# A change to a kernel

A Trainium2 kernel in raw Bass. Each change is traced through the code before it is run; then its result is given, and at the end why.

## The inputs

From the reference program:

~~~python
D_MODEL = 1024
BATCH = 1
SEQ = 128
DEPTH = 2
DEC_BATCH = 1
DEC_SEQ = 128
PAST_LEN = 128
GRID_W = 64
N_EVEN = (DEPTH + 1) // 2
N_ODD = DEPTH // 2
HEAD_DIM = 64
NAT_HEADS = 8
NAT_WIN_H = 8
NAT_WIN_W = 16
DIFF_HEADS = 4
NAT_WIDTH = NAT_HEADS * HEAD_DIM
DIFF_WIDTH = DIFF_HEADS * 2 * HEAD_DIM
EVEN_IN = 3 * NAT_WIDTH + 3 * DIFF_WIDTH
EVEN_OUT = NAT_WIDTH + DIFF_WIDTH
ROPE_THETA = 10000.0
Q_BLOCK = 128
DN_HEADS = 8
DN_DK = 128
DN_DV = 128
DN_QK_WIDTH = DN_HEADS * DN_DK
DN_WIDTH = DN_HEADS * DN_DV
DN_CONV_CH = 2 * DN_QK_WIDTH + DN_WIDTH
DN_CONV = 3
DN_CHUNK = 64
ODD_IN = DN_CONV_CH + 4 * DN_HEADS + DN_WIDTH
N_EXPERTS = 16
N_GROUPS = 4
EXPERTS_PER_GROUP = N_EXPERTS // N_GROUPS
TOP_K = 2
EXPERT_FF = 512
ALPHA = (2 * DEPTH) ** 0.25
BETA = (8 * DEPTH) ** -0.25
EPS = 1e-5
kernel_name = 'nat_diffattn_deltanet_moe_diffusion_step'
F32 = jnp.float32
~~~

The reference program's inputs, by name, type and shape:

~~~text
x_prompt: float32 [1, 128, 1024]
x_sample: float32 [1, 128, 1024]
cache_nat_k: float32 [1, 1, 128, 8, 64]
cache_nat_v: float32 [1, 1, 128, 8, 64]
cache_diff_k: float32 [1, 1, 128, 4, 2, 64]
cache_diff_v: float32 [1, 1, 128, 4, 128]
state_delta: float32 [1, 1, 2, 8, 128, 128]
c: float32 [1, 1024]
c_ctx: float32 [1024]
w_in_even: float32 [1, 1024, 3072]
w_out_even: float32 [1, 1024, 1024]
nat_bias: float32 [1, 8, 15, 31]
diff_lam: float32 [1, 4, 64]
diff_subln: float32 [1, 128]
w_in_odd: float32 [1, 1024, 4128]
conv_odd: float32 [1, 3, 3072]
a_log_odd: float32 [1, 2, 8]
dt_bias_odd: float32 [1, 2, 8]
onorm_odd: float32 [1, 128]
w_out_odd: float32 [1, 1024, 1024]
ada_w: float32 [2, 1024, 6144]
ada_b: float32 [2, 6144]
ln_g: float32 [2, 2, 1024]
ln_b: float32 [2, 2, 1024]
router_w: float32 [1024, 16]
router_b: float32 [16]
moe_wg: float32 [2, 16, 1024, 512]
moe_wu: float32 [2, 16, 1024, 512]
moe_wd: float32 [2, 16, 512, 1024]
~~~

## The kernel

This version passes the check below. Parts that the changes do not touch are left out, as marked.

~~~python
from contextlib import ExitStack
import math
import concourse.bass as bass
from concourse import mybir
P = 128
D = 1024
KC = D // P
T = 256
SLOT = 4096
RING = 6
DEPTH = 2
N_EXP = 16
# ... lines 13 to 23 left out
def full_cap(r):
    return T if r < 2 else min(T, 2 * T // (r - 1))
# ... lines 26 to 28 left out
SLOTS_PAD = 3 * T
# ... lines 30 to 39 left out
for _n, _w in (("ident", 128), ("mean", 128), ("le", 128), ("gt", 128), ("ge", 128), ("lt", 128),
               ("level", LEVELS * 128), ("half", (LEVELS - 1) * 128), ("iota", 128), ("tile5", 5), ("rank4", 4), ("rank16", 16),
# ... lines 42 to 48 left out
for _n, _w in (("cond", KC * 32), ("fold", 16), ("ada_b", 192), ("ln_g", 4 * 16), ("ln_b", 4 * 16), ("router", KC * 32),
               ("router_b", 16), ("subln", 1), ("onorm", 1), ("conv", 24 * 3), ("a_log", 16),
               ("dt_bias", 16), ("w_ab", KC * 32)):
# ... lines 52 to 54 left out
def build_program(nc, slots, x_t, consts, even_consts, params, nat_kc, nat_vc, diff_kc, diff_vc, nat_bias, lam_in, state0,
                  y_out, nk_out, nv_out, dk_out, dv_out, st_out):
    ctx = ExitStack()
    with ctx:
# ... lines 59 to 61 left out
        res = sb("res", [P, KC, T])
        act_t = sb("act_t", [P, KC, T])
# ... lines 64 to 69 left out
        rstd = sb("rstd", [P, T])[:, :]
        bank = [ctx.enter_context(nc.psum_tensor(f"bank{i}", [P, 512], F32)) for i in range(8)]
        def c_(name):
            a, b = CONST_W[name]
            return cst[:, a:b]
# ... lines 75 to 80 left out
        ident = c_("ident")
        sems = {}
        def S(name):
            if name not in sems:
                sems[name] = ctx.enter_context(nc.semaphore(name))
            return sems[name]
        slot_full = [S(f"slot_full{k}") for k in range(RING)]
        slot_free = [S(f"slot_free{k}") for k in range(RING)]
        mod_v = mod[:, :].rearrange("p (l j c s) -> p l j c s", l=DEPTH, j=6, c=KC)
        def gate_col(l, j, c, s):
            i = ((l * 6 + j) * KC + c) * 2 + s
# ... lines 92 to 144 left out
        xg = ar(KC * SLOTS_PAD, True).rearrange("p (c n) -> p c n", c=KC)
# ... lines 146 to 148 left out
        xe = ar(1024).rearrange("p (b c n) -> p b c n", b=2, c=KC)
# ... lines 150 to 179 left out
        act_flat = act_t[:, :, :].rearrange("p c n -> p (c n)")
        s0 = act_flat.rearrange("p (d h n) -> p d h n", d=2, h=HEADS)
        decay = [f.rearrange("p (u d h n) -> p u d h n", u=2, d=2, h=4) for f in (act_flat, dqkv[:, 0, 1024:3072])]
        def bcast(ap, n):
            return ap.unsqueeze(2).to_broadcast([ap.shape[0], ap.shape[1], n])
# ... lines 185 to 198 left out
        def meet(eng, name):
            meet_n[name] = meet_n.get(name, 0) + 1
            eng.drain().then_inc(S("phase_done"), 1)
            eng.wait_ge(S("phase_done"), 4 * meet_n[name])
# ... lines 203 to 211 left out
        def ada_rows(pe, job, bk, stored=None):
            k, t = at_ring(ADA_SLOTS[job])
            pe.wait_ge(slot_full[k], 16 * (t + 1))
            if job >= 1:
                pe.wait_ge(S("ada_stored"), job if stored is None else stored)
            w = ring[:, k, :].rearrange("p (c n) -> p c n", c=KC)
            for c in range(KC):
                j = c % 4
                last = pe.matmul(bk[32 * j:32 * j + 32, :], p_("cond")[:, 32 * c:32 * c + 32], w[:, c, :],
                                 start=(c < 4), stop=(c >= 4))
            last.then_inc(S("ada_rows"), 1)
        def ada_copy(act, job, bk):
            act.wait_ge(S("ada_rows"), job + 1)
            act.activation(ada_rowbuf[:, job % 2, :], bk[:, :], ACT.Copy).then_inc(S("ada_copied"), 1)
            act.sem_inc(slot_free[at_ring(ADA_SLOTS[job])[0]], 1)
        def ada_columns(pe, job, bk):
            pe.wait_ge(S("ada_copied"), job + 1)
            for m in range(4):
                last = pe.matmul(bk[:, 2 * m:2 * m + 2], ada_rowbuf[:, job % 2, m * P:(m + 1) * P], p_("fold")[:, 0:2],
                                 start=True, stop=True)
            last.then_inc(S("ada_sums"), 1)
        def ada_store(dve, job, bk):
            dve.wait_ge(S("ada_sums"), job + 1)
            sl = slice(8 * job, 8 * job + 8)
            dve.tensor_tensor(mod[:, sl], bk[:, 0:8], p_("ada_b")[:, sl], ALU.add).then_inc(S("ada_stored"), 1)
        def fold_norm(dve, ch, site, l, j):
            sl = slice(site * 16, site * 16 + 16)
            shift, scale = (mod_v[:, l, j + i].rearrange("p c s -> p (c s)") for i in range(2))
            ch.link(dve.tensor_scalar(scale, scale, 1.0, None, ALU.add))
            ch.link(dve.tensor_tensor(mod_g[:, sl], p_("ln_g")[:, sl], scale, ALU.mult))
# ... lines 242 to 271 stand in the diff
            if site % 2:
                log_exp_table(act)
# ... lines 274 to 300 stand in the diff
            if site < 3:
                dve.wait_ge(S("ln_norm"), 2 * site + 2)
                rv = res[:, 0:4, :].rearrange("p c (s n) -> p (c s) n", s=2)
# ... lines 304 to 316 stand in the diff
                                   ln_scaled[:, 64 + i:65 + i], ALU.mult, ALU.add).then_inc(S("res_scaled"), 1)
        def block_count(layer, n):
            return len(FULL) * layer + n + 1
        def last_of_rank(plan, n):
            return n + 1 == len(plan) or plan[n + 1][0][0] != plan[n][-1][0]
        def slot_of(n0, r, m):
            return at_ring(n0, SEQ.index((r, m)))[0]
        def either(eng, layer, signals, body, again=None):
            over = eng.value_load(flags[0:1, 2, 0:1], min_val=0, max_val=T)
            with eng.If(over > 0):
                body(FULL)
            with eng.Else():
                body(LEAN)
                for name in signals:
                    eng.wait_ge(S(name), block_count(layer, len(LEAN) - 1))
                    eng.sem_inc(S(name), len(FULL) - len(LEAN))
                if again:
                    name, done, more = again
                    eng.wait_ge(S(name), done)
                    eng.sem_inc(S(name), more)
        def transposes(pe, bk, srcs):
            for j, src in enumerate(srcs):
                last = pe.transpose(bk[:, j * P:(j + 1) * P], src, ident)
            return last
        def moe_pe(pe, layer, n0):
            L = layer
            for c in range(KC):
                j = c % 4
                last = pe.matmul(bank[1][32 * j:32 * j + 32, 0:T], p_("router")[:, c * 32:c * 32 + 32], act_t[:, c, :],
                                 start=(c < 4), stop=(c >= 4))
# ... lines 347 to 352 stand in the diff
                    pe.wait_ge(S("logits_copied"), L + 1)
                    for s_ in range(2):
# ... lines 355 to 360 stand in the diff
            pe.wait_ge(S("htok_copied"), 4 * (L + 1))
            pe.wait_ge(S("sel_ready"), 4 * L + 2)
            def first_slots():
                for c in range(KC):
                    for s in range(2):
                        last = pe.matmul(bank[2 + c // 4][:, (c % 4) * P:(c % 4 + 1) * P], h_tok[:, s, c * P:(c + 1) * P],
                                         sel[:, s, 0:P], start=(s == 0), stop=(s == 1))
                    if c % 4 == 3:
                        last.then_inc(S("xg_done"), 1)
            def rest_of_slots(base):
                pe.wait_ge(S("sel_ready"), 6 * L + 4)
                for c in range(KC):
                    if c >= 4:
                        pe.wait_ge(S("xg_copied"), base + c - 3)
# ... lines 375 to 381 left out
            def gate_up(parts, x, bk, final):
                wide = 64 // len(parts)
                for m in range(2):
                    ws = []
                    for r, at in parts:
                        k = wait_slot(pe, n0, SEQ.index((r, m)))
                        ws.append(ring[:, k, :].rearrange("p (c n) -> p c n", c=4))
                    for c in range(4):
                        for e, w in enumerate(ws):
# ... lines 391 to 398 left out
            def down(parts):
                wide = 64 // len(parts)
                ws = []
                for r, at in parts:
                    k = wait_slot(pe, n0, SEQ.index((r, 2)))
                    ws.append(ring[:, k, :].rearrange("p (f n) -> p f n", f=FC))
                for f in range(FC):
                    col = (f % 2) * P + (f // 2) * 64
                    for e, w in enumerate(ws):
# ... lines 408 to 412 left out
            def combine(b, first, final):
                for o in range(4):
                    for t in range(2):
                        d = 4 * t + o
                        last = pe.matmul(bank[4 + d // 2][:, (d % 2) * T:(d % 2) * T + T],
# ... lines 418 to 467 left out
        def moe_act(act, ch, layer, n0):
            L = layer
            act.wait_ge(S("logits_t"), L + 1)
            act.activation(logit_t, bank[1][:, 0:T], ACT.Copy).then_inc(S("logits_copied"), 1)
# ... lines 472 to 482 left out
            def rest_of_slots(base):
                for c in range(KC):
# ... lines 485 to 515 left out
        def moe_dve(dve, ch, layer, n0):
            L = layer
            ch.link(dve.memset(xg[:, :, 2 * T + P:SLOTS_PAD], 0.0))
# ... lines 519 to 522 left out
            ch.link(dve.tensor_tensor(biased.rearrange("p (s e) -> p s e", s=2), sv,
                                      p_("router_b").unsqueeze(1).to_broadcast([P, 2, 16]), ALU.add))
# ... lines 525 to 536 left out
            def first_best(dst, src, n, rank, top, tmp):
                sv_ = src.rearrange("p (s n) -> p s n", s=2)
# ... lines 539 to 541 left out
                ch.link(dve.tensor_tensor(tv, tv, rank.unsqueeze(1).to_broadcast([P, 2, n]), ALU.mult))
# ... lines 543 to 546 left out
            first_best(g2, gsc, 4, c_("rank4"), w2[:, 0:2], g8a[:, 0:8])
            in_group = g2.unsqueeze(2).to_broadcast([P, 8, 4])
# ... lines 549 to 553 left out
            first_best(oh1, masked, 16, c_("rank16"), w2[:, 0:2], r_b)
            ch.link(dve.scalar_tensor_tensor(masked, oh1, -3.0 * BIG, masked, ALU.mult, ALU.add))
            first_best(oh2, masked, 16, c_("rank16"), w2[:, 0:2], r_b)
            dve.tensor_tensor(chosen, oh1, oh2, ALU.add).then_inc(S("chosen_ready"), 1)
            dve.wait_ge(S("chosen_ready"), L + 1)
            ch.link(dve.tensor_tensor(r_a, chosen, scores, ALU.mult))
            ch.link(dve.tensor_reduce(w2[:, 2:4], r_a.rearrange("p (s e) -> p s e", s=2), AX, ALU.add))
            ch.link(dve.reciprocal(w2[:, 4:6], w2[:, 2:4]))
            ch.link(dve.tensor_tensor(gates.rearrange("p (s e) -> p s e", s=2), r_a.rearrange("p (s e) -> p s e", s=2),
                                      bcast(w2[:, 4:6], 16), ALU.mult))
            dve.wait_ge(S("rank_done"), L + 1)
            two = bank[1][:, 0:64].rearrange("p (k e) -> p k e", e=16)
            ch.link(dve.tensor_copy(s_first, bank[1][:, 0:32]))
            ch.link(dve.scalar_tensor_tensor(s_first[:, 16:32], two[:, 2], float(D), s_first[:, 16:32], ALU.mult, ALU.add))
            ch.link(dve.scalar_tensor_tensor(s_first, s_first, 1.0, chosen, ALU.add, ALU.mult))
            for s in range(2):
                fixed = s_first[:, 16 * s + FIXED[0]:16 * s + FIXED[1] + 1]
# ... lines 571 to 576 stand in the diff
            def over_k(ap):
                return ap.unsqueeze(2).to_broadcast([P, 16, 16])
            def over_e(ap):
                return ap.unsqueeze(1).to_broadcast([P, 16, 16])
            ch.link(dve.scalar_tensor_tensor(s_key, cnt, 16.0, c_("key16"), ALU.mult, ALU.add))
            ch.link(dve.tensor_tensor(s_le, over_e(s_key), over_k(s_key), ALU.is_le))
            ch.link(dve.tensor_reduce(s_at, s_le, AX, ALU.add))
            ch.link(dve.tensor_tensor(s_perm, over_e(s_at), over_k(c_("rank16")), ALU.is_equal))
            ch.link(dve.tensor_tensor(s_tmp, s_perm, over_e(c_("rank16")), ALU.mult))
            ch.link(dve.tensor_reduce(s_at, s_tmp, AX, ALU.add))
            dve.tensor_scalar(flags[:, 0, :], s_at, -3.0, 48.0, ALU.mult, ALU.add).then_inc(S("turns_ready"), 1)
            ch.link(dve.tensor_tensor(s_tmp, s_perm, over_e(cnt), ALU.mult))
            ch.link(dve.tensor_reduce(s_at, s_tmp, AX, ALU.add))
            ch.link(dve.tensor_tensor(s_at, s_at, c_("cap16"), ALU.subtract))
# ... lines 591 to 603 left out
            ch.link(dve.tensor_tensor(masked.rearrange("p (s e) -> p s e", s=2), s_first.rearrange("p (s e) -> p s e", s=2),
                                      s_off.unsqueeze(1).to_broadcast([P, 2, 16]), ALU.add))
            for k, oh in enumerate((oh1, oh2)):
                ch.link(dve.tensor_tensor(r_b, oh, masked, ALU.mult))
                ch.link(dve.tensor_reduce(place2[:, 2 * k:2 * k + 2], r_b.rearrange("p (s e) -> p s e", s=2), AX, ALU.add))
            ch.link(dve.tensor_tensor(place_t.rearrange("p (k t) -> p k t", t=5), bcast(place2, 5),
                                      c_("tile5").unsqueeze(1).to_broadcast([P, 4, 5]), ALU.subtract))
            def selection(t0, t1, chain):
                n = (t1 - t0) * P
                for s in range(2):
                    for k, dst in enumerate((sel[:, s, t0 * P:t1 * P], eq[:, s, 0:n])):
                        i5 = (2 * k + s) * 5
                        last = dve.tensor_tensor(dst.rearrange("p (t n) -> p t n", n=P),
                                                 c_("iota").unsqueeze(1).to_broadcast([P, t1 - t0, P]),
# ... lines 618 to 623 left out
            for src, dst in ((s_first, rank_r), (gates, gate_r)):
                for s in range(2):
                    ch.post(dve.tensor_tensor(s_two[:, 16 * s:16 * s + 16, :], s_perm, over_e(src[:, 16 * s:16 * s + 16]), ALU.mult))
# ... lines 627 to 629 left out
            if L == 0:
                dve.wait_ge(S("ada_stored"), ADA_MOE0)
# ... lines 632 to 639 left out
            def picks(plan, n):
                wide = 64 // len(plan[n])
                for s in range(2):
                    for e, (r, at) in enumerate(plan[n]):
                        col = 16 * s + r
                        last = dve.tensor_scalar(pick[:, s, :].rearrange("p (b n) -> p b n", n=64)[:, :, wide * e:wide * e + wide],
                                                 c_("iota")[:, at % P:at % P + wide].unsqueeze(1).to_broadcast([P, 2, wide]),
# ... lines 647 to 660 left out
                        picks(plan, n + 1)
                if plan is LEAN:
                    dve.wait_ge(S("sel_ready"), 6 * L + 4)
                    dve.sem_inc(S("sel_ready"), 2)
                    dve.sem_inc(S("full_step"), 2)
            either(dve, L, ("he_ready", "gates_moved", "pick_ready"), experts)
            for b in range(4):
                if b < 2:
                    dve.wait_ge(S("moe_out"), b + 1 + 2 * L)
                dve.wait_ge(S("res_scaled"), 2 * KC * L + 2 * b + 2)
                for o in range(2):
                    for s in range(2):
                        c = 2 * b + o
                        r = res[:, c, s * P:(s + 1) * P]
# ... lines 675 to 681 stand in the diff
            def experts(plan):
                for n, parts in enumerate(plan):
                    if n == 0 or (n == 1 and plan is LEAN):
                        pool.sem_inc(S("xe_ready"), 1)
                        continue
                    wide = 64 // len(parts)
                    if n == 2 or (n == 1 and plan is FULL):
                        pool.wait_ge(S("xg_copied"), 12 * L + (10 if plan is LEAN else 12))
                    for e, (r, j) in enumerate(parts):
                        at = pool.value_load(flags[0:1, 1, r:r + 1], min_val=0, max_val=2 * T + (2 * 64 if plan is LEAN else 0))
                        if n >= 2 and e == 0:
                            pool.wait_ge(S("gu_done"), block_count(L, n - 2))
# ... lines 694 to 699 stand in the diff
                w = ring[:, k, :].rearrange("p (c n) -> p c n", c=KC)
                for b in range(2):
# ... lines 702 to 725 stand in the diff
        def heads4(ap):
            return ap.rearrange("p (h n) -> p h n", h=4)
        def mask4(ap):
            return ap.unsqueeze(1).to_broadcast([P, 4, P])
        def level_mask(name, lv):
            at = lv - 1 if name == "half" else lv
            return mask4(c_(name)[:, at * P:(at + 1) * P])
        def per_head(x, s, d, u):
            i = (s * 2 + d) * 8 + 4 * u
            return bcast(x[:, i:i + 4], P)
        def delta_pe(pe):
            def tr(i):
                pe.wait_ge(S("conv_done"), i + 1)
                if i >= 2:
# ... lines 740 to 743 left out
            for i in range(24):
# ... lines 745 to 747 left out
                w = ring[:, k, :].rearrange("p (c n) -> p c n", c=KC)
                for c in range(KC):
                    last = pe.matmul(bank[i % 3][:, 0:T], w[:, c, (i % 4) * P:(i % 4 + 1) * P], act_t[:, c, :],
                                     start=(c == 0), stop=(c == KC - 1))
                last.then_inc(S("z_done"), 1)
                if i == 20:
                    for s in range(2):
                        for c in range(KC):
                            last = pe.matmul(bank[3][:, s * 32:s * 32 + 32], act_t[:, c, s * P:(s + 1) * P],
                                             p_("w_ab")[:, c * 32:c * 32 + 32], start=(c == 0), stop=(c == KC - 1))
# ... lines 758 to 760 left out
                if i % 4 == 3:
                    ada_rows(pe, ADA_MOE0 + i // 4, bank[6])
                if i % 4 == 1 and i >= 5:
                    ada_columns(pe, ADA_MOE0 + i // 4 - 1, bank[6])
            pe.wait_ge(S("z_copied"), 24)
            for q in range(2):
                k = wait_slot(pe, OIN0, 12 + q)
                w = ring[:, k, :].rearrange("p (c n) -> p c n", c=KC)
                for s in range(2):
# ... lines 770 to 774 left out
                    for c in range(KC):
                        last = pe.matmul(bank[2 * q + s][:, :], act_t[:, c, s * P:(s + 1) * P], w[:, c, :],
                                         start=(c == 0), stop=(c == KC - 1))
                    last.then_inc(S("dg_done"), 1)
                    if q == 0 and s == 1:
                        pe.wait_ge(S("g_ready"), 1)
                        gv = g_tok.rearrange("p (s d h) -> p s d h", s=2, d=2)
                        for i, (m, d) in enumerate((("le", 0), ("ge", 1), ("gt", 0), ("lt", 1))):
                            last = pe.matmul(bank[7][:, i * 16:i * 16 + 16], c_(m), gv[:, :, d, :], start=True, stop=True)
# ... lines 784 to 794 left out
                if q == 0:
                    ada_columns(pe, ADA_ODD - 1, bank[6])
# ... lines 797 to 799 left out
            pe.wait_ge(S("ada_stored"), ADA_ODD)
            for s in range(2):
                for u in range(2):
# ... lines 803 to 807 left out
                    for d, name in enumerate(("LM", "Y")):
                        pe.wait_ge(S(("gm_forward", "gm_backward")[d]), i + 1)
                        pe.matmul(bank[4 * u + d][:, :], c_(DIRS[d][1]), w[name].rearrange("p h n -> p (h n)"),
# ... lines 811 to 851 left out
                for u in range(2):
# ... lines 853 to 858 left out
                    for d, name in enumerate(("LM", "LT")):
# ... lines 860 to 865 left out
                for u in range(2):
# ... lines 867 to 869 left out
                    for j in range(4):
                        for d, name in enumerate(("X", "Y")):
# ... lines 872 to 874 left out
                    if s == 0:
                        pe.wait_ge(S("kd_ready"), u + 1)
                        for d, name in enumerate(("LM", "LT")):
# ... lines 878 to 894 left out
        def delta_act(act, ch):
            ab = ab_raw.rearrange("p (s n) -> p s n", s=2)
            for i in range(24):
# ... lines 898 to 902 left out
                act.activation(zpad[:, i % 3, :, 1:129], bank[i % 3][:, 0:T].rearrange("p (s n) -> p s n", s=2),
# ... lines 904 to 906 left out
                if i % 4 == 0 and i >= 4:
                    ada_copy(act, ADA_MOE0 + i // 4 - 1, bank[6])
# ... lines 909 to 911 left out
                if 4 <= i < 20:
                    act.wait_ge(S("tok_copied"), i - 3)
                    for s in range(2):
                        h = s * 16 + i - 4
                        act.activation(square[:, s, :], dqkv[:, s, (i - 4) * P:(i - 3) * P], ACT.Square,
# ... lines 917 to 923 left out
            ada_copy(act, ADA_ODD - 1, bank[6])
# ... lines 925 to 951 left out
            for i, (dst, d) in enumerate(((ev, 0), (ev, 1), (kv, 0), (kv, 1))):
# ... lines 953 to 980 left out
            for s in range(2):
                for q in range(2):
                    act.wait_ge(S("dot_done"), 2 * s + q + 1)
                    act.activation(act_t[:, 4 * q:4 * q + 4, s * P:(s + 1) * P],
# ... lines 985 to 988 left out
        def delta_pool(pool, ch):
            pool.memset(zpad, 0.0).then_inc(S("pad_zero"), 1)
            def masked_forward(s, u):
                pool.tensor_tensor(sets[u]["LM"], mask4(c_(DIRS[0][0])), per_head(g_tok, s, 0, u), ALU.mult)\
# ... lines 993 to 996 left out
            for s in range(2):
                for u in range(2):
                    pool.wait_ge(S("dt_ready"), 4 * s + 2 * u + 1)
                    pool.tensor_tensor(decay[s][:, u, 0], decay[s][:, u, 0], mask4(c_(DIRS[0][0])), ALU.mult)\
# ... lines 1001 to 1005 left out
                for lv in range(1, LEVELS):
# ... lines 1007 to 1011 left out
                    for u in range(2):
# ... lines 1013 to 1018 left out
                        pool.tensor_tensor(decay[s][:, u, 1], w["XT"], level_mask("half", lv), ALU.mult)\
                            .then_inc(S("xtm_ready"), 1)
                for u in range(2):
                    pool.wait_ge(S("x_summed"), lev(s, LEVELS - 1, u))
                    pool.tensor_tensor(decay[s][:, u, 1], sets[u]["XT"], mask4(c_(DIRS[1][0])), ALU.mult)\
# ... lines 1024 to 1042 left out
        def delta_dve(dve, ch):
            ab = ab_raw.rearrange("p (s n) -> p s n", s=2)
            cw = p_("conv").rearrange("p (i j) -> p i j", j=3)
            def to_tok(i):
                dve.wait_ge(S("tok_done"), i + 1)
                dve.tensor_copy(dqkv[:, :, i * P:(i + 1) * P], bank[4 + i % 2][:, 0:T].rearrange("p (s n) -> p s n", s=2))\
# ... lines 1049 to 1055 left out
            for i in range(24):
# ... lines 1057 to 1065 left out
                if i % 4 == 2 and i >= 6:
                    ada_store(dve, ADA_MOE0 + i // 4 - 1, bank[6])
# ... lines 1068 to 1083 left out
            ch.link(dve.tensor_tensor(xv, ab[:, :, 0:16], p_("dt_bias").unsqueeze(1).to_broadcast([P, 2, 16]), ALU.add))
# ... lines 1085 to 1091 left out
            dve.tensor_tensor(g_tok.rearrange("p (s n) -> p s n", s=2), sp_a.rearrange("p (s n) -> p s n", s=2),
                              negA.unsqueeze(1).to_broadcast([P, 2, 16]), ALU.mult).then_inc(S("g_ready"), 1)
# ... lines 1094 to 1098 left out
            ada_store(dve, ADA_ODD - 1, bank[6])
# ... lines 1100 to 1113 left out
            def masked_backward(s, u):
                dve.tensor_tensor(sets[u]["Y"], mask4(c_(DIRS[1][0])), per_head(g_tok, s, 1, u), ALU.mult)\
                    .then_inc(S("gm_backward"), 1)
            for s in range(2):
# ... lines 1118 to 1120 left out
                for u in range(2):
# ... lines 1122 to 1127 left out
                    ch.link(dve.tensor_tensor(decay[s][:, u, 1], decay[s][:, u, 1], mask4(c_(DIRS[1][0])), ALU.mult))
# ... lines 1129 to 1138 left out
                for u in range(2):
                    dve.wait_ge(S("x0_copied"), 2 * s + u + 1)
                    dve.tensor_tensor(decay[s][:, u, 0], sets[u]["X"], level_mask("half", 1), ALU.mult)\
                        .then_inc(S("xm_ready"), 1)
                for lv in range(1, LEVELS):
                    for u in range(2):
                        w = sets[u]
                        dve.wait_ge(S("dx_done"), lev(s, lv, u))
                        if lv < LEVELS - 1:
                            ch.link(dve.tensor_tensor(w["X"], w["X"], ps(4 * u + 2), ALU.add))
                            dve.tensor_tensor(decay[s][:, u, 0], w["X"], level_mask("half", lv + 1), ALU.mult)\
# ... lines 1150 to 1156 left out
                for u in range(2):
                    dve.wait_ge(S("x_summed"), lev(s, LEVELS - 1, u))
                    dve.tensor_tensor(decay[s][:, u, 0], sets[u]["XT"], mask4(c_(DIRS[0][0])), ALU.mult)\
# ... lines 1160 to 1190 left out
            dve.wait_ge(S("ada_stored"), ADA_ODD)
# ... lines 1192 to 1197 left out
        def _(pe):
            pe.wait_ge(S("params_in"), 16)
            pe.wait_ge(S("cond_ready"), 1)
            for job in range(ADA_FIRST):
                ada_rows(pe, job, bank[6])
                ada_columns(pe, job, bank[6])
            pe.wait_ge(S("ident_in"), 16)
            meet(pe, "pe")
            for n in range(12):
                q, s = n // 2, n % 2
                k = wait_slot(pe, EIN0, 2 * q)
                w = ring[:, k, :].rearrange("p (c n) -> p c n", c=KC)
                if n >= 4:
                    pe.wait_ge(S("proj_copied"), n - 3)
                for c in range(KC):
                    last = pe.matmul(bank[n % 4][:, :], act_t[:, c, s * P:(s + 1) * P], w[:, c, :],
                                     start=(c == 0), stop=(c == KC - 1))
                last.then_inc(S("proj_done"), 1)
                if s == 0 and q >= 1:
                    ada_columns(pe, ADA_FIRST + q - 1, bank[6])
                if s == 1:
                    ada_rows(pe, ADA_FIRST + q, bank[6])
            ada_columns(pe, ADA_PROJ - 1, bank[6])
# ... lines 1221 to 1233 left out
            pe.wait_ge(S("ada_stored"), ADA_PROJ)
# ... lines 1235 to 1281 left out
            for p in range(19):
# ... lines 1283 to 1286 left out
                if p >= 3:
                    pv(p - 3)
                if p in (0, 3, 6):
                    ada_rows(pe, ADA_PROJ + p // 3, bank[5])
                if p in (1, 4, 7):
                    ada_columns(pe, ADA_PROJ + p // 3, bank[5])
            for g in range(4):
                kind, s = g // 2, g % 2
                pe.wait_ge(S("o_copied"), 4)
                if kind == 1:
                    pe.wait_ge(S("o_normed"), 1)
                for j in range(4):
                    last = pe.transpose(bank[g][:, j * P:(j + 1) * P], o_tok[:, s, kind * 512 + j * P:kind * 512 + (j + 1) * P], ident)
                last.then_inc(S("ot_done"), 1)
# ... lines 1301 to 1316 stand in the diff
                    for j in range(4):
                        last = pe.transpose(bank[2 * s + q + 2][:, j * P:(j + 1) * P], res[:, 4 * q + j, s * P:(s + 1) * P], ident)
                    last.then_inc(S("yt_done"), 1)
        @block.scalar
        def _(act):
            ch = Chain(act, "act_step")
            act.wait_ge(S("params_in"), 16)
            act.activation(p_("cond"), p_("cond"), ACT.Silu).then_inc(S("cond_ready"), 1)
            ada_copy(act, 0, bank[6])
            act.wait_ge(S("x_in"), 16)
            act.activation(res[:, :, :], act_t[:, :, :], ACT.Copy, scale=ALPHA).then_inc(S("alpha_x"), 1)
            for job in range(1, ADA_FIRST):
                ada_copy(act, job, bank[6])
            act.wait_ge(S("alpha_x"), 1)
            act.wait_ge(S("first_mod"), 1)
            for c in range(4, KC):
                for s in range(2):
                    a = act_t[:, c, s * P:(s + 1) * P]
                    act.activation(a, a, ACT.Identity, scale=mod_v[:, 0, 1, c, s:s + 1], bias=mod_v[:, 0, 0, c, s:s + 1])
            meet(act, "act")
# ... lines 1337 to 1339 left out
            for n in range(12):
                q, s = n // 2, n % 2
                if s == 0 and q >= 1:
                    ada_copy(act, ADA_FIRST + q - 1, bank[6])
# ... lines 1344 to 1356 left out
            ada_copy(act, ADA_PROJ - 1, bank[6])
# ... lines 1358 to 1375 left out
            for p in range(19):
# ... lines 1377 to 1387 left out
                    ptc(p - 2)
                if p in (0, 3, 6):
                    ada_copy(act, ADA_PROJ + p // 3, bank[5])
                if p >= 3 and (p - 3) % 4 == 3:
                    oc((p - 3) // 4)
            act.wait_ge(S("o_ms"), 1)
            ch.link(act.activation(rms[:, 0:8], rms[:, 0:8], ACT.Ln))
            act.activation(rms[:, 0:8], rms[:, 0:8], ACT.Exp, scale=-0.5).then_inc(S("o_rms"), 1)
            for g in range(2):
                act.wait_ge(S("ot_done"), g + 1)
                act.activation(act_t[:, 0:4, g * P:(g + 1) * P], bank[g][:, :].rearrange("p (c n) -> p c n", c=4), ACT.Copy)\
                   .then_inc(S("ot_copied"), 1)
            for g in range(2):
                act.wait_ge(S("ot_done"), g + 3)
# ... lines 1402 to 1417 stand in the diff
                act.activation(y_tok[:, s, q * 512:(q + 1) * 512], bank[g + 2][:, :], ACT.Copy).then_inc(S("y_ready"), 1)
        @block.vector
        def _(dve):
            ch = Chain(dve, "dve_step")
            dve.wait_ge(S("params_in"), 16)
            for i, name in enumerate(("ln_g", "ln_b")):
                ch.link(dve.tensor_scalar(ln_scaled[:, 64 * i:64 * i + 48], p_(name)[:, 0:48], ALPHA, None, ALU.mult))
                ch.link(dve.tensor_copy(ln_scaled[:, 64 * i + 48:64 * i + 64], p_(name)[:, 48:64]))
            ch.link(dve.tensor_scalar(sub_g, p_("subln"), 1.0 - (0.8 - 0.6 * math.exp(0.0)), None, ALU.mult))
            for job in range(ADA_FIRST):
                ada_store(dve, job, bank[6])
            dve.wait_ge(S("ada_stored"), ADA_FIRST)
            ch.link(dve.tensor_scalar(mod_v[:, 0, 1], mod_v[:, 0, 1], 1.0, None, ALU.add))
            dve.wait_ge(S("x_in"), 16)
            dve.wait_ge(S("alpha_x"), 1)
            dve.sem_inc(S("first_mod"), 1)
            av = act_t[:, 0:4, :].rearrange("p c (s n) -> p (c s) n", s=2)
            ch.link(dve.tensor_tensor(av, av, bcast(mod_v[:, 0, 1, 0:4].rearrange("p c s -> p (c s)"), P), ALU.mult))
            ch.link(dve.tensor_tensor(av, av, bcast(mod_v[:, 0, 0, 0:4].rearrange("p c s -> p (c s)"), P), ALU.add))
            meet(dve, "dve")
# ... lines 1438 to 1441 left out
            for q in range(6):
                if q >= 1:
                    ada_store(dve, ADA_FIRST + q - 1, bank[6])
# ... lines 1445 to 1448 left out
                src = bank[n % 4][:, :].rearrange("p (h a b n) -> p h a b n", h=8, a=2, b=2)
# ... lines 1450 to 1452 left out
                ch.link(dve.tensor_tensor(t1, bank[n % 4][:, :].rearrange("p (h n) -> p h n", h=8),
                                          ec_("rope_c").unsqueeze(1).to_broadcast([P, 8, 64]), ALU.mult))
                for b in range(2):
                    for a in range(2):
                        ch.link(dve.tensor_tensor(t2[:, :, a, b, :], src[:, :, a, 1 - b, :],
                                                  sn[:, a, b, :].unsqueeze(1).to_broadcast([P, 8, 16]), ALU.mult))
# ... lines 1459 to 1465 left out
            ada_store(dve, ADA_PROJ - 1, bank[6])
# ... lines 1467 to 1476 left out
            for p in range(17):
                if p < 16:
                    mxp(p)
                if p in (2, 5, 8):
                    ada_store(dve, ADA_PROJ + p // 3, bank[5])
# ... lines 1482 to 1496 left out
                                             ALU.mult, ALU.add).then_inc(S("p_ready"), 1)
            dve.wait_ge(S("o_copied"), 4)
            ov = o_tok[:, :, 512:1024]
            dve.wait_ge(S("pv_done"), 16)
            dve.wait_ge(S("out_done"), 64)
            ch.link(dve.tensor_tensor(o_sq.rearrange("p (s n) -> p s n", s=2), ov, ov, ALU.mult))
            ch.link(dve.tensor_reduce(rms[:, 0:8], o_sq.rearrange("p (h n) -> p h n", h=8), AX, ALU.add))
            dve.tensor_scalar(rms[:, 0:8], rms[:, 0:8], 1.0 / P, EPS, ALU.mult, ALU.add).then_inc(S("o_ms"), 1)
            dve.wait_ge(S("o_rms"), 1)
            for s in range(2):
                oh = o_tok[:, s, 512:1024].rearrange("p (h n) -> p h n", h=4)
                ch.link(dve.tensor_tensor(oh, oh, bcast(rms[:, 4 * s:4 * s + 4], P), ALU.mult))
            dve.sem_inc(S("o_normed"), 1)
            dve.wait_ge(S("ada_stored"), ADA_EVEN)
# ... lines 1511 to 1526 stand in the diff
            sp.dma_start(ident, consts[:, 0:P]).then_inc(S("ident_in"), 16)
            for k in range(RING):
                sp.dma_start(ring[:, k, :], slots[k]).then_inc(slot_full[k], 16)
                if k == ADA_FIRST - 1:
                    sp.dma_start(cst[:, P:N_CONST], consts[:, P:N_CONST]).then_inc(S("consts_in"), 16)
            for pos in range(RING, N_SLOTS):
                k = pos % RING
                layer = 0 if MOE0 <= pos < MOE0 + 3 * N_EXP else 1 if pos >= MOE1 else None
                row = pos
                if layer is not None:
                    n0 = (MOE0, MOE1)[layer]
                    r, m = SEQ[pos - n0]
                    if pos == n0 + 3 * len(FIXED):
                        sp.wait_ge(S("turns_ready"), layer + 1)
# ... lines 1541 to 1548 left out
        def _(pool):
            ch = Chain(pool, "pool_step")
            pool.dma_start(act_t[:, :, :], x_t).then_inc(S("x_in"), 16)
            pool.wait_ge(slot_full[0], 16)
            for dst, src in ((nkc, nat_kc), (nvc, nat_vc), (dkc, diff_kc), (dvc, diff_vc), (bias, nat_bias), (lam_p, lam_in), (even_c, even_consts)):
                pool.dma_start(dst, src).then_inc(S("even_in"), 16)
            pool.wait_ge(S("cond_ready"), 1)
            meet(pool, "pool")
            pool.wait_ge(S("even_in"), 112)
            pool.wait_ge(S("consts_in"), 16)
            pool.tensor_tensor(bias, bias, ec_("window").unsqueeze(1).to_broadcast([P, 8, P]), ALU.add).then_inc(S("bias_ready"), 1)
# ... lines 1560 to 1574 left out
def shape_constants():
# ... lines 1576 to 1579 left out
    out = {"ident": r == c, "mean": np.full((P, P), 1.0 / D), "le": r <= c, "gt": r > c, "ge": r >= c, "lt": r < c}
    out["level"] = np.concatenate([((r >> (k + 1)) == (c >> (k + 1))) & ((r >> k) % 2 != (c >> k) % 2)
                                   for k in range(LEVELS)], 1)
    out["half"] = np.concatenate([np.where((r >> k) % 2 == 0, r >= c, r <= c) for k in range(1, LEVELS)], 1)
# ... lines 1584 to 1594 left out
    out["key16"] = np.broadcast_to(16.0 - np.arange(16) + sum(1e4 * (2 - k) * (np.arange(16) == e) for k, e in enumerate(FIXED)), (P, 16))
# ... lines 1596 to 1598 left out
def kernel(**inputs):
# ... lines 1600 to 1609 left out
    def moe_slots(l):
        out = []
        for e in range(N_EXP):
            g, u = (a[n][l, e].reshape(KC, P, 2, 256) for n in ("moe_wg", "moe_wu"))
# ... lines 1614 to 1619 left out
    for at, block in ((MOE0, moe_slots(0)), (MOE1, moe_slots(1)), (EOUT0, rows(a["w_out_even"][0], 512)),
                      (OOUT0, rows(a["w_out_odd"][0], 512))):
        order.update({at + i: w for i, w in enumerate(block)})
    for at, block in ((EIN0, rows(a["w_in_even"][0], 512)),
                      (OIN0, rows(np.concatenate([w_odd[:, :3072], w_odd[:, 3104:]], 1), 512))):
        order.update({at + i + min(i, 6): w for i, w in enumerate(block)})
# ... lines 1626 to 1628 left out
    x_t = np.ascontiguousarray(x.reshape(2, P, KC, P).transpose(3, 2, 0, 1).reshape(P, KC, T))
# ... lines 1630 to 1671 left out
~~~

## The check

Each version is built for the chip and then run in the instruction-level simulator with its race detector on. The run must end, and the outputs must be finite and agree with the reference within bounds. A version can fail by a data race, a semaphore race, a deadlock, NaN or inf, wrong values, a read of memory that it has not written, or a refusal by the build. The simulator fills memory that was never written with NaN and refuses most reads of bytes that still belong to an earlier tile. The race detector takes semaphore waits and drains, with what follows from them, as order. Queue order serves between TensorE's matmuls and transposes, except in the row-tile case below; on another engine it does not order a compute instruction's write after an earlier compute instruction's read, whatever the distance. It also counts as data races, when nothing orders them, two engines on one PSUM bank and 32-partition quadrant, reads included; two matmuls from different row tiles of one tiling mode into one bank and quadrant; and two Pool instructions in which different Q7 cores both read or both write the same 16 partitions, the cores being counted from each operand's start partition. A wait on an engine's compute instruction covers its earlier compute instructions. Most reads of SBUF or PSUM bytes last written under another tensor's name are refused, padding included.

## Change 1, to the kernel above

~~~diff
--- before.py
+++ after.py
@@ -242,30 +242,40 @@
             ch.link(dve.tensor_tensor(mod_b[:, sl], p_("ln_b")[:, sl], scale, ALU.mult))
             ch.link(dve.tensor_tensor(mod_b[:, sl], mod_b[:, sl], shift, ALU.add))
         LN_JOBS = {0: (13, 14, 15), 2: (22, 23)}
-        LN_JOB_BANKS = (4, 5, 0)
+        LN_JOB_BANKS = (4, 6, 7)
         LN_BANKS = ((6, 7), (0, 1), (6, 7), (0, 1))
+        RES_READY = [(0, 2, 4, 6, 7), (0, 2, 4, 6), (0, 2, 4, 6, 7), (0, 2, 4, 6)]
+        def res_parts(site):
+            return sum(len(p) for p in RES_READY[:site])
+        def mean_of(pe, site, c):
+            if c in RES_READY[site]:
+                pe.wait_ge(S("res_ready"), res_parts(site) + RES_READY[site].index(c) + 1)
+            last = pe.matmul(bank[LN_BANKS[site][0]][:, 0:T], c_("mean"), res[:, c, :], start=(c == 0), stop=(c == KC - 1))
+            if c == KC - 1:
+                last.then_inc(S("ln_mean"), 1)
         def ln_pe(pe, site):
-            for half, (name, src) in enumerate((("ln_mean", res), ("ln_var", act_t))):
-                for c in range(KC):
-                    if half == 0 and c % 2 == 0:
-                        pe.wait_ge(S("res_ready"), 4 * site + c // 2 + 1)
-                    if half == 1 and c % 4 == 0:
-                        pe.wait_ge(S("ln_sq"), 2 * site + c // 4 + 1)
-                    last = pe.matmul(bank[LN_BANKS[site][half]][:, 0:T], c_("mean"), src[:, c, :], start=(c == 0), stop=(c == KC - 1))
-                last.then_inc(S(name), 1)
-                if site in LN_JOBS:
-                    ada_rows(pe, LN_JOBS[site][half], bank[LN_JOB_BANKS[half]], LN_JOBS[site][0])
-            if site in LN_JOBS:
-                jobs = LN_JOBS[site]
+            jobs = LN_JOBS.get(site, ())
+            for c in range(0 if site % 2 else 6, KC):
+                mean_of(pe, site, c)
+            if jobs:
+                ada_rows(pe, jobs[0], bank[LN_JOB_BANKS[0]], jobs[0])
+            for c in range(KC):
+                if c % 2 == 0:
+                    pe.wait_ge(S("ln_sq"), 4 * site + c // 2 + 1)
+                last = pe.matmul(bank[LN_BANKS[site][1]][:, 0:T], c_("mean"), act_t[:, c, :], start=(c == 0), stop=(c == KC - 1))
+            last.then_inc(S("ln_var"), 1)
+            if jobs:
+                ada_rows(pe, jobs[1], bank[LN_JOB_BANKS[1]], jobs[0])
                 ada_columns(pe, jobs[0], bank[LN_JOB_BANKS[0]])
-                for k in range(2, len(jobs)):
-                    ada_rows(pe, jobs[k], bank[LN_JOB_BANKS[k]], jobs[0])
-                for k in range(1, len(jobs)):
-                    ada_columns(pe, jobs[k], bank[LN_JOB_BANKS[k]])
+            for k in range(2, len(jobs)):
+                pe.wait_ge(S("ln_eps"), site + 1)
+                ada_rows(pe, jobs[k], bank[LN_JOB_BANKS[k]], jobs[0])
+            if site < 3:
+                pe.wait_ge(S("ln_h"), 2 * site + 2)
         def ln_act(act, ch, site):
-            for h in range(2):
-                act.wait_ge(S("ln_centred"), 2 * site + h + 1)
-                act.activation(act_t[:, 4 * h:4 * h + 4, :], res[:, 4 * h:4 * h + 4, :], ACT.Square).then_inc(S("ln_sq"), 1)
+            for h in range(4):
+                act.wait_ge(S("ln_centred"), 4 * site + h + 1)
+                act.activation(act_t[:, 2 * h:2 * h + 2, :], res[:, 2 * h:2 * h + 2, :], ACT.Square).then_inc(S("ln_sq"), 1)
             jobs = LN_JOBS.get(site, ())
             if jobs:
                 ada_copy(act, jobs[0], bank[LN_JOB_BANKS[0]])
@@ -274,27 +284,28 @@
             act.wait_ge(S("ln_eps"), site + 1)
             ch.link(act.activation(rstd, rstd, ACT.Ln))
             act.activation(rstd, rstd, ACT.Exp, scale=-0.5).then_inc(S("ln_rstd"), 1)
-            for k in range(1, len(jobs)):
-                ada_copy(act, jobs[k], bank[LN_JOB_BANKS[k]])
             if site < 3:
-                act.wait_ge(S("ln_norm"), 2 * site + 2)
+                act.wait_ge(S("ln_norm"), 2 * site + 1)
                 for c in range(4, KC):
                     for s in range(2):
                         i = site * 16 + 2 * c + s
                         last = act.activation(act_t[:, c, s * P:(s + 1) * P], res[:, c, s * P:(s + 1) * P], ACT.Identity,
                                               scale=mod_g[:, i:i + 1], bias=mod_b[:, i:i + 1])
                 last.then_inc(S("ln_h"), 1)
+            for k in range(1, len(jobs)):
+                ada_copy(act, jobs[k], bank[LN_JOB_BANKS[k]])
         def ln_dve(dve, ch, site):
             dve.wait_ge(S("ln_mean"), site + 1)
             banks = [bank[b][:, 0:T] for b in LN_BANKS[site]]
             halves = [res[:, 4 * h:4 * h + 4, :] for h in range(2)]
-            for h in range(2):
-                dve.tensor_tensor(halves[h], halves[h], banks[0].unsqueeze(1).to_broadcast([P, 4, T]),
+            for h in range(4):
+                pair = res[:, 2 * h:2 * h + 2, :]
+                dve.tensor_tensor(pair, pair, banks[0].unsqueeze(1).to_broadcast([P, 2, T]),
                                   ALU.subtract).then_inc(S("ln_centred"), 1)
             dve.wait_ge(S("ln_var"), site + 1)
             dve.tensor_scalar(rstd, banks[1], EPS, None, ALU.add).then_inc(S("ln_eps"), 1)
             dve.wait_ge(S("ln_rstd"), site + 1)
-            dve.wait_ge(S("ln_centred"), 2 * site + 2)
+            dve.wait_ge(S("ln_centred"), 4 * site + 4)
             for h in (1, 0):
                 dve.tensor_tensor(halves[h], halves[h], rstd.unsqueeze(1).to_broadcast([P, 4, T]),
                                   ALU.mult).then_inc(S("ln_norm"), 1)
@@ -304,13 +315,12 @@
                 av = act_t[:, 0:4, :].rearrange("p c (s n) -> p (c s) n", s=2)
                 ch.link(dve.tensor_tensor(av, rv, bcast(mod_g[:, site * 16:site * 16 + 8], P), ALU.mult))
                 dve.tensor_tensor(av, av, bcast(mod_b[:, site * 16:site * 16 + 8], P), ALU.add).then_inc(S("ln_h"), 1)
-            for k, job in enumerate(LN_JOBS.get(site, ())):
-                ada_store(dve, job, bank[LN_JOB_BANKS[k]])
+            if site in LN_JOBS:
+                ada_store(dve, LN_JOBS[site][0], bank[LN_JOB_BANKS[0]])
         def ln_pool(pool, site):
             pool.wait_ge(S("ln_norm"), 2 * site + 2)
             if site < 3:
                 pool.wait_ge(S("ln_h"), 2 * site + 2)
-            meet(pool, "pool")
             for c in range(KC):
                 i = site * 16 + 2 * c
                 pool.tensor_scalar(res[:, c, :], res[:, c, :], ln_scaled[:, 0 + i:i + 1],
@@ -347,6 +357,8 @@
             last.then_inc(S("logits_t"), 1)
             for n in range(4):
                 s, q = n // 2, n % 2
+                if n == 2:
+                    pe.wait_ge(S("ada_stored"), LN_JOBS[2 * L][0] + 1)
                 transposes(pe, bank[2 + n], [act_t[:, 4 * q + j, s * P:(s + 1) * P] for j in range(4)])\
                     .then_inc(S("htok_done"), 1)
                 if n == 0:
@@ -355,6 +367,8 @@
                         last = pe.matmul(bank[0][:, s_ * 16:s_ * 16 + 16], logit_t[:, s_ * P:(s_ + 1) * P], p_("fold"),
                                          start=True, stop=True)
                     last.then_inc(S("logits"), 1)
+            for k in range(1, len(LN_JOBS[2 * L])):
+                ada_columns(pe, LN_JOBS[2 * L][k], bank[LN_JOB_BANKS[k]])
             pe.wait_ge(S("chosen_ready"), L + 1)
             pe.matmul(bank[1][:, 0:32], c_("lt"), chosen, start=True, stop=True)
             pe.matmul(bank[1][:, 32:64], c_("mean"), chosen, start=True, stop=True).then_inc(S("rank_done"), 1)
@@ -571,6 +585,8 @@
                 dve.tensor_tensor(sel[:, s, 0:P].rearrange("p (e n) -> p e n", e=2),
                                   c_("iota")[:, 0:64].unsqueeze(1).to_broadcast([P, 2, 64]), bcast(fixed, 64),
                                   ALU.is_equal).then_inc(S("sel_ready"), 1)
+            for k in range(1, len(LN_JOBS[2 * L])):
+                ada_store(dve, LN_JOBS[2 * L][k], bank[LN_JOB_BANKS[k]])
             ch.link(dve.tensor_copy(cnt, two[:, 2]))
             ch.link(dve.tensor_tensor(cnt, cnt, two[:, 3], ALU.add))
             ch.link(dve.tensor_scalar(cnt, cnt, float(D), None, ALU.mult))
@@ -675,7 +691,7 @@
                         last = dve.scalar_tensor_tensor(r, bank[4 + b][:, o * T + s * P:o * T + (s + 1) * P],
                                                         gate_col(layer, 5, c, s), r, ALU.mult, ALU.add)
                 last.then_inc(S("res_ready"), 1)
-            dve.wait_ge(S("res_ready"), 8 * L + 8)
+            dve.wait_ge(S("res_ready"), res_parts(2 * L + 2))
         def moe_pool(pool, ch, layer):
             L = layer
             pool.wait_ge(S("flags_ready"), L + 1)
@@ -694,6 +710,8 @@
                         last = pool.tensor_copy(xe[:, n % 2, :, wide * e:wide * e + wide], xg[:, :, bass.ds(at + j, wide)])
                     last.then_inc(S("xe_ready"), 1)
             either(pool, L, ("xe_ready",), experts)
+        def out_bank(q, b, o):
+            return bank[5][:, 0:T] if (q, b, o) == (1, 1, 1) else bank[2 * q + b][:, o * T:(o + 1) * T]
         def out_pe(pe, layer, n0):
             for q in range(2):
                 k = wait_slot(pe, n0, q)
@@ -702,24 +720,31 @@
                     for o in range(2):
                         m = 2 * b + o
                         for c in range(KC):
-                            last = pe.matmul(bank[2 * q + b][:, o * T:(o + 1) * T], w[:, c, m * P:(m + 1) * P],
+                            last = pe.matmul(out_bank(q, b, o), w[:, c, m * P:(m + 1) * P],
                                              act_t[:, c, :], start=(c == 0), stop=(c == KC - 1))
-                    last.then_inc(S("mix_done"), 1)
+                        if o == 1 or (q, b) == (1, 1):
+                            last.then_inc(S("mix_done"), 1)
+                    if q + b:
+                        for c in range(4 * q + 2 * b - 2, 4 * q + 2 * b):
+                            mean_of(pe, 2 * layer, c)
         def out_dve(dve, ch, layer, n0):
             for q in range(2):
                 for b in range(2):
-                    dve.wait_ge(S("mix_done"), 4 * layer + 2 * q + b + 1)
+                    dve.wait_ge(S("mix_done"), 5 * layer + 2 * q + b + 1)
                     if layer == 1:
                         dve.wait_ge(S("res_scaled"), KC + 4 * q + 2 * b + 2)
                     for o in range(2):
+                        if o == 1 and (q, b) == (1, 1):
+                            last.then_inc(S("res_ready"), 1)
+                            dve.wait_ge(S("mix_done"), 5 * layer + 5)
                         for s in range(2):
                             c = 4 * q + 2 * b + o
                             r = res[:, c, s * P:(s + 1) * P]
-                            last = dve.scalar_tensor_tensor(r, bank[2 * q + b][:, o * T + s * P:o * T + (s + 1) * P],
+                            last = dve.scalar_tensor_tensor(r, out_bank(q, b, o)[:, s * P:(s + 1) * P],
                                                             gate_col(layer, 2, c, s), r, ALU.mult, ALU.add)
                     last.then_inc(S("res_ready"), 1)
                 dve.sem_inc(slot_free[at_ring(n0, q)[0]], 1)
-            dve.wait_ge(S("res_ready"), 8 * layer + 4)
+            dve.wait_ge(S("res_ready"), res_parts(2 * layer + 1))
         DIRS = (("le", "gt"), ("ge", "lt"))
         def lev(s, lv, u):
             return s * 2 * (LEVELS - 1) + 2 * (lv - 1) + u + 1
@@ -1301,16 +1326,12 @@
             pe.wait_ge(S("ot_copied"), 4)
             out_pe(pe, 0, EOUT0)
             ln_pe(pe, 0)
-            meet(pe, "pe")
             moe_pe(pe, 0, MOE0)
             ln_pe(pe, 1)
-            meet(pe, "pe")
             delta_pe(pe)
             ln_pe(pe, 2)
-            meet(pe, "pe")
             moe_pe(pe, 1, MOE1)
             ln_pe(pe, 3)
-            meet(pe, "pe")
             for s in range(2):
                 for q in range(2):
                     pe.wait_ge(S("res_scaled"), 3 * KC + 4 * q + 4)
@@ -1402,16 +1423,12 @@
                 act.activation(act_t[:, 4:8, g * P:(g + 1) * P], bank[2 + g][:, :].rearrange("p (c n) -> p c n", c=4),
                                ACT.Copy, scale=sub_g).then_inc(S("ot_copied"), 1)
             ln_act(act, ch, 0)
-            meet(act, "act")
             moe_act(act, ch, 0, MOE0)
             ln_act(act, ch, 1)
-            meet(act, "act")
             delta_act(act, ch)
             ln_act(act, ch, 2)
-            meet(act, "act")
             moe_act(act, ch, 1, MOE1)
             ln_act(act, ch, 3)
-            meet(act, "act")
             for g in range(4):
                 s, q = g // 2, g % 2
                 act.wait_ge(S("yt_done"), g + 1)
@@ -1511,16 +1528,12 @@
             fold_norm(dve, ch, 0, 0, 3)
             out_dve(dve, ch, 0, EOUT0)
             ln_dve(dve, ch, 0)
-            meet(dve, "dve")
             moe_dve(dve, ch, 0, MOE0)
             ln_dve(dve, ch, 1)
-            meet(dve, "dve")
             delta_dve(dve, ch)
             ln_dve(dve, ch, 2)
-            meet(dve, "dve")
             moe_dve(dve, ch, 1, MOE1)
             ln_dve(dve, ch, 3)
-            meet(dve, "dve")
         @block.sync
         def _(sp):
             sp.dma_start(par[:, :], params).then_inc(S("params_in"), 16)
~~~

### Trace

1. The hunks, in order.
- `LN_JOB_BANKS` goes from (4, 5, 0) to (4, 6, 7). `RES_READY`, `res_parts` and `mean_of` are new.
- `ln_pe`: at even sites only c = 6, 7 of the mean remain. `ln_sq` is counted in fours. Only `ada_columns` of jobs[0] stays. New waits on `ln_eps` and `ln_h`.
- `ln_act`: four Squares. The `ln_norm` wait drops to `2 * site + 1`. `ada_copy` of jobs k ≥ 1 moves behind the Identity activations.
- `ln_dve`: four subtracts, `ln_centred` in fours, only jobs[0] stored.
- `ln_pool`: `meet` removed.
- `moe_pe`: an `ada_stored` wait before the transposes into bank[4]; `ada_columns` of jobs k ≥ 1 on banks 6, 7.
- `moe_dve`: `ada_store` of those jobs; final `res_ready` wait.
- `out_bank`, `out_pe`, `out_dve`: chunk 7 goes to bank[5]; `mix_done` in fives; mean matmuls interleaved.
- Four `meet` calls removed on PE, ACT, DVE.

2. Counts. `res_parts` gives 0, 5, 9, 14, 18 for sites 0 to 4. `out_dve` increments `res_ready` after c = 1, 3, 5, after c = 6 and after c = 7: five. `mean_of` at site 0 waits 1, 2, 3, 4, 5 for c = 0, 2, 4, 6, 7, which matches. `moe_dve` adds four: 6..9, and site 1 waits 5+1..5+4. Site 2 waits 10..14, site 3 waits 15..18. The final waits are `res_parts(1)` = 5, `res_parts(2)` = 9, `res_parts(3)` = 14, `res_parts(4)` = 18. `mix_done`: one each for (0,0), (0,1), (1,0), two for (1,1); DVE waits 5L+1..5L+4, then 5L+5. `ln_centred` and `ln_sq` run 4·site+1..4·site+4 on both sides. Each has one incrementing engine and the counts agree.

3. Does the interleaved mean group in bank[6] survive? In `out_pe`, (q,b) = (0,1) issues c = 0, 1; (1,0) issues c = 2, 3; (1,1) issues c = 4, 5; `ln_pe` adds 6, 7. The Trainium skill, "PSUM — Partial Sum Buffer", states that a first matmul clears the bits of only its own bank; the matmuls in between target banks 2, 3 and 5. The sum is intact. PE writes bank[5] for chunk 7 while DVE reads bank[3] for chunk 6 after `mix_done` 5L+4: different banks. Earlier readers of banks 5 and 6 in the attention and delta phases are partly in lines left out; in the attention phase the printed `ada_store` calls on bank[5] and bank[6] precede `dve.wait_ge(S("ada_stored"), ADA_EVEN)` and the `res_ready` increments that `mean_of` waits for.

4. Does job[1]'s `ada_rows` into bank[6] overrun DVE's reads of the mean? The subtracts read `banks[0]` = bank[6] and increment `ln_centred`; ACT waits for 4·site+4 before its last Square; PE waits `ln_sq` 4·site+4 at c = 6 of the variance. `ada_rows(jobs[1])` follows, so it is ordered. Job 15 into bank[7] follows `pe.wait_ge(S("ln_eps"), site + 1)`, the increment of the DVE read of `banks[1]`. Both close.

5. `ada_rowbuf[:, job % 2]` at site 0. `ada_copy(15)` overwrites slot 1, read by `ada_columns(13)`. It waits `ada_rows` ≥ 16, and PE issues `ada_rows(15)` after `ada_columns(13)`; matmuls complete in program order. `ada_columns(14)` and `(15)` wait `ada_copied` 15 and 16; ACT issues those copies before `moe_act`, needing only `ada_rows`, so no cycle forms. `ada_store(14)` in `moe_dve` waits `ada_sums` 15, and PE reaches `ada_columns` before its `chosen_ready` wait. The transposes into bank[4] at n = 2 wait `ada_stored` ≥ 14, DVE's read of bank[4]. bank[5] at n = 3 was last read before `res_ready` 5.

6. The lowered `ln_norm` wait. DVE scales `halves[1]` first, so count 2·site+1 covers res chunks 4..7, which are all that ACT reads for c = 4..7. ACT's writes to `act_t[:, 4:8]` follow PE's variance reads through `ln_var`, `ln_eps`. That is enough. `ln_h` has two incrementing engines, but every printed wait is for 2·site+2, the sum of both, and the next site's increments follow PE's wait.

7. What the removed `meet` ordered, site 0 and 2, entering the MoE. PE now waits `ln_h` ≥ 2·site+2 before the router matmuls read `act_t` and write bank[1]; bank[1] was read by `out_dve` before `res_ready`. `pe.matmul(bank[0]...` is covered the same way. `moe_dve` opens with `dve.memset(xg[:, :, 2 * T + P:SLOTS_PAD], 0.0)`; `xg` comes from `ar(...)`, whose overlaps are in lines left out. DVE has by then waited `ln_mean`, and PE before that waited `ot_copied` 4, so attention work on PE and ACT is behind it. Some of Pool's earlier accesses are not printed.

8. Site 1, entering the delta phase. `delta_pe` writes bank[i % 3] after `ln_h` ≥ 4; DVE read banks 0, 1 before its `ln_h` increment, and a wait on that instruction covers the earlier ones. `ada_rows` into bank[6] at i = 3 follows DVE's reads of banks 4..7 in `moe_dve` by the same wait; job 16 waits `ada_stored` 16, met by the moved stores. `pool.memset(zpad, 0.0)` follows `ln_pool`'s waits. `ln_pool` rewrites `res` after `ln_h` ≥ 2·site+2, which covers both readers; `out_dve` waits `res_scaled` at layer 1.

9. Site 3, the final transposes. `ln_pool` waits only `ln_norm` ≥ 8. PE waits `res_scaled` 3·8+4 = 28 and 32, then writes banks 2..5. DVE's reads of banks 4, 5 in `moe_dve` precede `res_ready` 18, which `mean_of` awaited. ACT writes `y_tok` after `yt_done`. Ordered.

10. Use of stored jobs. Job j writes `mod[:, 8j:8j+8]`; index ((l·6+j)·8+c)·2+s puts row (0,5) at 80..95, (1,0) at 96, (1,5) at 176..191 = jobs 22, 23 if job numbers map directly. `gate_col(1, 5, c, s)` for c ≥ 4 then reads job 23's bytes, written by `ada_store(23)` on DVE in mid `moe_dve`. Is that same-engine read ordered? `dve.wait_ge(S("ada_stored"), ADA_MOE0)` runs only for L == 0. After the store come `ch.link` instructions, and a wait on a later DVE instruction covers the earlier store; `Chain` itself is left out. `sem_inc(S("o_normed"))` directly after a link implies that a link waits.

11. bank[6] and bank[7] in the MoE. `combine` writes `bank[4 + d // 2]` after DVE's `ada_store` reads them. The stores precede `turns_ready` and the later `sel_ready` increments; `pe.wait_ge(S("sel_ready"), 4 * L + 2)` covers only increments issued before the stores, while `rest_of_slots` waits 6L+4, issued after them. Do `gate_up` or `down` touch banks 6, 7 earlier? Their banks are in lines left out. That first wait, 4L+2 = 6 at L = 1, sits beside 6L+4: at six increments per layer it is already met at L = 1. `first_slots` then depends on its call site. `rank_done` does not order the `sel` writes, and the removed `meet` stood before all of them, so the change does not alter this; the lines that supply the order are left out.

12. Weighing. No printed count disagrees, no cycle appears, and every printed bank reuse has a closing wait. The riskiest new access is PE's `ada_rows` into bank[6] right after the variance, closed by `pe.wait_ge(S("ln_sq"), 4 * site + c // 2 + 1)` at c = 6. The open risk is a data race on aliased buffers or on banks 6, 7 in unprinted MoE lines once the barriers are gone. On the printed lines the version is expected to pass.

Verdict before the run: it passes the check (chance of passing: 57 in 100).

### Result

The version passed the check. It also gave the right result on a Trainium2 chip.

## Why change 1 passed

A near version failed with a data race:

~~~text
PsumBankConflict: PSUM bank conflict (core 0): DVE READ(bank3) and the earlier PE WRITE(bank3) both use PSUM bank 3, partitions 0-31, and nothing orders them: the earlier instruction is PE instruction #496 and engine DVE is only synchronized with PE instructions through #488.
Prior Instruction I-696 :  PE Matmult out=[dt.float32@bank3_set+256:[[512, 128], [1, 256]]] in=[dt.float32@act_t_set+1792:[[2048, 128], [1, 256]], dt.float32@ring_set+12160:[[24576, 128], [1, 128]]] start_tensor_calc=False stop_tensor_calc=True tile_size=(128, 128) tile_position=(0, 0)  update:S[mix_done]++1
[cut]
~~~

From that version to this one:

~~~diff
--- before.py
+++ after.py
@@ -711,4 +711,6 @@
                     last.then_inc(S("xe_ready"), 1)
             either(pool, L, ("xe_ready",), experts)
+        def out_bank(q, b, o):
+            return bank[5][:, 0:T] if (q, b, o) == (1, 1, 1) else bank[2 * q + b][:, o * T:(o + 1) * T]
         def out_pe(pe, layer, n0):
             for q in range(2):
@@ -719,5 +721,5 @@
                         m = 2 * b + o
                         for c in range(KC):
-                            last = pe.matmul(bank[2 * q + b][:, o * T:(o + 1) * T], w[:, c, m * P:(m + 1) * P],
+                            last = pe.matmul(out_bank(q, b, o), w[:, c, m * P:(m + 1) * P],
                                              act_t[:, c, :], start=(c == 0), stop=(c == KC - 1))
                         if o == 1 or (q, b) == (1, 1):
@@ -739,5 +741,5 @@
                             c = 4 * q + 2 * b + o
                             r = res[:, c, s * P:(s + 1) * P]
-                            last = dve.scalar_tensor_tensor(r, bank[2 * q + b][:, o * T + s * P:o * T + (s + 1) * P],
+                            last = dve.scalar_tensor_tensor(r, out_bank(q, b, o)[:, s * P:(s + 1) * P],
                                                             gate_col(layer, 2, c, s), r, ALU.mult, ALU.add)
                     last.then_inc(S("res_ready"), 1)
~~~

The weakest place is the last block of `out_pe`. The condition `if o == 1 or (q, b) == (1, 1):` signals `mix_done` after chunk 6, so `out_dve` passes its wait for 5·layer+4 and reads chunk 6 in bank[3] while PE is still accumulating chunk 7. `out_bank` keeps the two apart: `bank[5][:, 0:T] if (q, b, o) == (1, 1, 1)`. DVE reads bank[5] only after `dve.wait_ge(S("mix_done"), 5 * layer + 5)`.

The near version wrote chunk 7 to `bank[2 * q + b][:, o * T:(o + 1) * T]`, that is bank 3, columns 256 to 511. I-696 writes `bank3_set+256` and increments `mix_done`; it is PE instruction #496, and DVE is synchronized only through #488, eight matmuls (KC) earlier, the end of chunk 6. The DVE instruction is cut from the message; the printed DVE reads of bank 3 that follow only the wait for the end of chunk 6 are the two chunk 6 reads in `out_dve`, columns 0 to 127 and 128 to 255. In the code before the change, the single `mix_done` increment after both halves of a bank protected these lines.

The rule comes from the message and from the Trainium skill, "PSUM — Partial Sum Buffer": two engines on one bank and quadrant collide even at disjoint columns, with error 1004 and wrong reads. The near version on a chip: not run.

The trace in hindsight. Step 3 decided it: "PE writes bank[5] for chunk 7 while DVE reads bank[3] for chunk 6". Step 12 ranked another access as riskiest. The arithmetic of step 10 is right: the printed index gives 80..95 for (0,5), 96 for (1,0), 176..191 for (1,5), so it stands. Steps 3, 7, 8, 10 and 11 rested on left-out lines; step 8 took `ADA_MOE0` as 16 and assumed the order of Pool's calls, neither of which is printed; step 10 guessed that a link waits and that job numbers map directly. The pass settles, for the check, the doubts about aliased buffers, banks 6 and 7 in the MoE, and the `sel_ready` wait.

To carry over. When a semaphore increment is moved to fire after part of a PSUM bank is written, check that the matmuls still to come target a different bank or quadrant from the one the released reader touches, or are ordered behind that reader; disjoint columns of one bank and quadrant are not enough.
